# A change to a kernel

A Trainium2 kernel in Tile. Each change is traced through the code before it is run; then its result is given, and at the end why.

## The inputs

From the reference program:

~~~python
D_MODEL = 1024
BATCH = 1
SEQ = 512
DEPTH = 1
CHUNK = 64
Q_BLOCK = 128
FOX_HEADS = 8
FOX_HEAD_DIM = 64
FOX_WIDTH = FOX_HEADS * FOX_HEAD_DIM
MLSTM_HEADS = 4
MLSTM_INNER = D_MODEL
MLSTM_V_DIM = MLSTM_INNER // MLSTM_HEADS
MLSTM_QK_DIM = MLSTM_V_DIM // 2
CONV_WIDTH = 4
D_FF = -(-(8 * D_MODEL) // (3 * 256)) * 256
FOX_FORGET_BIAS = 3.0
MLSTM_FORGET_BIAS = 3.0
LN_EPS = 1e-5
IN_SPLITS = (FOX_WIDTH, FOX_WIDTH, FOX_WIDTH, FOX_HEADS,
             MLSTM_INNER, MLSTM_INNER, MLSTM_HEADS, MLSTM_HEADS, MLSTM_INNER,
             D_MODEL, D_MODEL)
D_IN = sum(IN_SPLITS)
kernel_name = "hybrid_fox_mlstm_adaln_deepnorm_block"
_first_inputs = setup_inputs
_narrow_inputs = setup_inputs
~~~

The reference program's inputs, by name, type and shape:

~~~text
x: float32 [1, 512, 1024]
c: float32 [1, 1024]
w_ada: float32 [1, 1024, 6144]
b_ada: float32 [1, 6144]
w_in: float32 [1, 1024, 6672]
b_in: float32 [1, 6672]
conv_w: float32 [1, 4, 1024]
conv_b: float32 [1, 1024]
w_mq: float32 [1, 4, 256, 128]
w_mk: float32 [1, 4, 256, 128]
mh_norm_g: float32 [1, 1024]
w_pa: float32 [1, 512, 1024]
w_pb: float32 [1, 1024, 1024]
w_out: float32 [1, 1024, 1024]
ln1_g: float32 [1, 1024]
ln1_b: float32 [1, 1024]
w_ffn_in: float32 [1, 1024, 5632]
w_ffn_down: float32 [1, 2816, 1024]
ln2_g: float32 [1, 1024]
ln2_b: float32 [1, 1024]
~~~

## The kernel

This version passes the check below. Parts that the changes do not touch are left out, as marked.

~~~python
import math
from contextlib import ExitStack
import concourse.bass as bass
import concourse.tile as tile
from concourse import bass_utils, mybir
from concourse._compat import with_exitstack
F32 = mybir.dt.float32
F32R = mybir.dt.float32r
BF16 = mybir.dt.bfloat16
AF = mybir.ActivationFunctionType
ALU = mybir.AluOpType
PSUM = bass.MemoryType.PSUM
DRAM = bass.MemoryType.DRAM
P = 128
D = 1024
S = 512
KT = 8
TB = 4
DFF = 2816
FT = DFF // P
NH = 8
MH = 4
QK_OFF = {"fq": 0, "fk": 512, "mu": 1544, "mo": 3600, "ga": 4624, "gb": 5648}
FM_BIAS = {"fq": 0, "fk": 4, "mu": 8, "mo": 16, "ga": 24, "gb": 32}
GV = 528
GVH = 264
EPS = 1e-5
# ... lines 28 to 34 stand in the diff
    out = [("start", k) for k in range(KT)]
    out += [("gv", j) for j in range(4)]
    def mu(h):
        return [("mu", 2 * h), ("mu", 2 * h + 1)]
    def mvqk(h):
        return [("mv", 2 * h), ("mv", 2 * h + 1), ("mqk", h)]
    out += mvqk(0)
    out += [("fq", 2), ("fk", 2)]
    out += mu(1) + mvqk(1)
# ... lines 44 to 57 left out
    out += [("wo", k) for k in range(KT)]
    for f in range(FT):
        out += [("fg", f), ("fu", f)]
    for q in range(4):
        out += [("dn", q * 6 + j) for j in range(6)]
    return out
def chunk_width(key):
    n, i = key
    if n == "start":
        return len(START) * P
    if n == "gv":
        return 2 * GV
    if n == "mqk":
        return 512
    if n == "pa":
        return 512
    if n == "dn" and i % 6 == 5:
# ... lines 75 to 81 stand in the diff
    V, A, G, T = nc.vector, nc.scalar, nc.gpsimd, nc.tensor
    const = ctx.enter_context(tc.tile_pool(name="const", bufs=1))
    dram = ctx.enter_context(tc.tile_pool(name="dram", bufs=1, space=DRAM))
# ... lines 85 to 103 stand in the diff
    conv_b = colt[:, 120:128]
# ... lines 105 to 111 stand in the diff
    o = 0
    for key in PLAN:
        offs[key] = o
# ... lines 115 to 124 stand in the diff
        st["dma"] = nc.sync.dma_start(raw[:, :w], wpk[offs[key]:offs[key] + P * w].rearrange("(p w) -> p w", p=P))
# ... lines 126 to 136 stand in the diff
            emit_chunk(st["n"])
            st["n"] += 1
    def get(key, ahead=AHEAD):
        prefetch(key, ahead)
        return st["tiles"].pop(key)
    def mm3(ps, lhs, rhs, first, last, pin=False):
        lh, ll = lhs
        rh, rl = rhs
        m = T.matmul(ps, lh, rh, start=first, stop=False)
        if pin:
            tc.keep_in_program_order(m)
        T.matmul(ps, lh, rl, start=False, stop=False)
        T.matmul(ps, ll, rh, start=False, stop=last)
    def split(hi, lo, src):
# ... lines 151 to 160 stand in the diff
        V.bn_aggr(mv, stt)
        rs = small.tile([P, 1], F32, tag="lnrs", name="lnrs")
        V.tensor_scalar(rs, mv[:, 1:2], EPS, None, ALU.add)
        G.tensor_tensor(rs, rs, mhalf, ALU.pow)
        return mv[:, 0:1], rs
    def nmr(mu_, rs):
        t = small.tile([P, 1], F32, tag="nmr", name="nmr")
        V.tensor_scalar(t, mu_, rs, -1.0, ALU.mult, ALU.mult)
        return t
    def after(ins, prev):
        tc.add_manual_dep(ins.ins, prev.ins.name, mybir.DependencyInfo(mybir.DependencyClass.NoSync, mybir.DependencyReason.DATA), reason="issue order")
        return ins
    def scope(**kw):
        e = ExitStack()
        return e, e.enter_context(tc.tile_pool(**kw))
    h_s, hp = scope(name="hp", bufs=1)
    hhi = hp.tile([P, KT, S], F32R, name="hhi")
    hlo = hp.tile([P, KT, S], F32R, name="hlo")
# ... lines 179 to 184 stand in the diff
    def s_tile(name):
        return ps.tile([P, S], F32, tag="s", name=name)
    def tr_tile(name):
        return ps.tile([P, S], F32, tag="tr", name=name)
    def o_tile(name):
        return ps.tile([P, S], F32, tag="o", name=name)
    rot = {"i": 0}
# ... lines 192 to 198 stand in the diff
        e = bg["e"]
        bg["e"] += 1
        pool = xs if e < 16 and e % 4 >= 2 else adap
        wt = pool.tile([P, VW], F32, tag="adaw", name=f"adaw{e}", bufs=2)[:, 0:D]
        tc.keep_in_program_order(nc.sync.dma_start(wt, wada[e]))
        return e, wt
    def ada_reduce(e, wt, pin=False):
        t = small.tile([P, 1], F32, tag="adas", name=f"adas{e}")
        r_ = V.tensor_tensor_reduce(wt, wt, cb, 1.0, 0.0, ALU.mult, ALU.add, t)
# ... lines 208 to 213 stand in the diff
    ks = {}
    qs = {}
    mup = {}
    def evac_fm(name, b, ps):
        bc = FM_BIAS[name] + b
        bias = b_in[:, bc:bc + 1]
        halves = (slice(0, 64), slice(64, 128))
        if name == "fq":
            for hh in range(2):
                own, oth = halves[hh], halves[1 - hh]
                th = fox.tile([P, S], F32R, tag=f"qh{hh}", name=f"qh{hh}_{b}")
                tl = fox.tile([P, S], F32R, tag=f"ql{hh}", name=f"ql{hh}_{b}")
                A.activation(th[own, :], ps[own, :], AF.Identity, bias=bias[own])
                V.scalar_tensor_tensor(tl[own, :], ps[own, :], bias[own], th[own, :].bitcast(F32), ALU.add, ALU.subtract)
                nc.gpsimd.dma_start(th[oth, :], th[own, :])
                nc.gpsimd.dma_start(tl[oth, :], tl[own, :])
                qs[2 * b + hh] = (th, tl)
        elif name == "fk":
            for hh in range(2):
                own, oth = halves[hh], halves[1 - hh]
                t = fox.tile([P, S], F32R, tag=f"k{hh}", name=f"k{hh}_{b}")
                A.activation(t[own, :], ps[own, :], AF.Identity, bias=bias[own])
                V.scalar_tensor_tensor(t[oth, :], ps[own, :], bias[own], t[own, :].bitcast(F32), ALU.add, ALU.subtract)
                ks[2 * b + hh] = t
        elif name == "mu":
            t = mla.tile([P, S + 3], F32, tag="mup", name=f"mup{b}", bufs=3)
            G.memset(t[:, 0:3], 0.0)
            A.activation(t[:, 3:], ps, AF.Identity, bias=b_in[:, bc:bc + 1])
            mup[b] = t
        elif name == "mo":
# ... lines 244 to 247 left out
            A.activation(t, ps, AF.Tanh, bias=halfc[:, bc:bc + 1], scale=0.5)
            V.tensor_scalar(t, t, 1.0, halfc[:, 40 + b:41 + b], ALU.add, ALU.mult)
            return t
    xs_s, xs = scope(name="xs", bufs=4)
    crow = xs.tile([1, D], F32, name="crow", bufs=1)
    nc.sync.dma_start(crow, c.rearrange("(a d) -> a d", a=1))
    xts = []
    for tb in range(TB):
        xt = xs.tile([P, D], F32, tag="xt", name=f"xt{tb}")
        tc.keep_in_program_order(nc.sync.dma_start(xt, x[tb * P:(tb + 1) * P, :]))
        xts.append(xt)
    aw = [ada_load(), ada_load()]
    tc.keep_in_program_order(nc.sync.dma_start(colt, cols))
    for hf in range(2):
        s_ = slice(hf * S, hf * S + S)
# ... lines 263 to 301 stand in the diff
    V.tensor_scalar(halfc[:, 0:40], b_in, 0.5, None, ALU.mult)
    V.tensor_scalar(halfc[:, 40:48], mh_g, 0.5, None, ALU.mult)
# ... lines 304 to 309 stand in the diff
        return hhi[:, k, sl], hlo[:, k, sl]
    def gemm_fm(name, b):
        hi, lo = get((name, b))
        if name in ("ga", "gb") and b > 1:
            for _ in range(3):
                ada_block()
        ps = acc_tile(f"{name}{b}")
        for k in range(KT):
            s_ = slice(k * P, (k + 1) * P)
            mm3(ps, (hi[:, s_], lo[:, s_]), hk(k), k == 0, k == KT - 1)
            if k in (3, KT - 1):
# ... lines 321 to 324 left out
    def fill(n):
        while n > 0 and queue:
            try:
                next(queue[0])
                n -= 1
            except StopIteration:
                queue.pop(0)
    def drain():
        fill(10 ** 6)
    gvt = [fox.tile([P, GVH], F32, tag="pT", name=f"gvt{i}") for i in range(2)]
    for i in range(2):
        after(nc.sync.dma_start(gvt[i], gvb[i * GVH:(i + 1) * GVH].partition_broadcast(P)), st["dma"])
    mvt = {0: fox.tile([P, S], F32, tag="mvt", name="mvt0", bufs=1)}
    after(nc.sync.dma_start(mvt[0], mvb[0:S].partition_broadcast(P)), st["dma"])
    gpre = fox.tile([P, TB, 16], F32, name="gpre", bufs=1)
    v = fox.tile([P, TB, 512], F32, tag="v", name="v", bufs=1)
    gvw = [get(("gv", j), ahead=0) for j in range(4)]
    gv_bank = (acc_tile, acc_tile, s_tile, s_tile, acc_tile, acc_tile, o_tile, o_tile)
    def gv_half(hf, *tbs_):
        pg = {tb: gv_bank[hf * TB + tb](f"gv{hf}{tb}") for tb in tbs_}
        for j in range(4):
            hi, lo = gvw[j]
# ... lines 347 to 350 left out
        for tb in tbs_:
# ... lines 352 to 356 left out
    for tb in range(TB):
# ... lines 358 to 363 left out
    A.activation(g1_, g1_, AF.Exp, scale=-1.0)
    gate_act = A.activation(g1_, g1_, AF.Ln, bias=1.0)
    V.scalar_tensor_tensor(lf, gpre[:, :, 0:12], 0.0, g1_, ALU.min, ALU.subtract)
    for tb in range(2, TB):
# ... lines 368 to 381 left out
    for tb in range(TB):
# ... lines 383 to 391 left out
    for tb in range(TB):
# ... lines 393 to 395 left out
    A.activation(em, em, AF.Exp, scale=-1.0)
    nM = fox.tile([4, S], F32, tag="pT", name="nM")
# ... lines 398 to 400 left out
    def conv(b):
# ... lines 402 to 407 left out
        A.activation(th, xc, AF.Tanh, scale=0.5)
# ... lines 409 to 411 left out
        hi = mla.tile([P, S], F32R, tag="uhi", name=f"uhi{b}")
        lo = mla.tile([P, S], F32R, tag="ulo", name=f"ulo{b}")
# ... lines 414 to 424 left out
        A.activation(t, gemm_done.pop((name, f)), AF.Tanh, bias=halfc[:, bc:bc + 1], scale=0.5)
# ... lines 426 to 437 left out
    def prep(h):
# ... lines 439 to 443 left out
        for tb in range(TB):
            ps = acc_tile(f"mv{h}_{tb}")
            for k in range(KT):
                hi, lo = (w0, w1)[k // 4]
                s_ = slice((k % 4) * 256, (k % 4) * 256 + 256)
                mm3(ps[:, :256], hk(k, slice(tb * P, (tb + 1) * P)), (hi[:, s_], lo[:, s_]), k == 0, k == KT - 1)
            vt = mla.tile([P, 256], F32, tag="th", name=f"vt{h}_{tb}", bufs=1)
            V.tensor_tensor(vt, ps[:, :256], mvt[h // 2][:, (h % 2) * 256:(h % 2) * 256 + 256], ALU.add)
            split(vh[:, tb, 0:256], vl[:, tb, 0:256], vt)
            yield
        vx[h] = (vh, vl)
        hi, lo = get(("mqk", h))
        for i, dst in ((0, mq), (1, mk)):
            ps = acc_tile(f"mqk{h}_{i}")
            for k in range(2):
                s_ = slice((i * 2 + k) * P, (i * 2 + k + 1) * P)
                uh, ul = us[2 * h + k]
                mm3(ps, (hi[:, s_], lo[:, s_]), (uh, ul), k == 0, k == 1)
            t = mla.tile([P, S], F32, tag=f"qk{i}", name=f"qk{i}_{h}")
            A.copy(t, ps)
            dst[h] = t
        yield
    def fox_scores(h):
        fb = fox.tile([P, S], F32, tag="fb", name=f"fb{h}")
        nc.scalar.dma_start(fb, rowd[4 + h:5 + h, :].rearrange("a s -> (a s)").partition_broadcast(P))
        qh, ql = qs[h]
        kt = ks[h]
        Ps = []
        for qb in range(TB):
            n = (qb + 1) * P
            m = max(n, 256)
            ps = s_tile(f"fs{h}_{qb}")
            T.matmul(ps[:, :m], qh[:, qb * P:n], kt[:, :m], start=True, stop=False)
            T.matmul(ps[:, :m], ql[:, qb * P:n], kt[:, :m], start=False, stop=False)
            T.matmul(ps[:, qb * P:n], identb, maskb, start=False, stop=True)
            L = fox.tile([P, n], F32, tag=f"L{qb}", name=f"L{h}_{qb}")
            mx = small.tile([P, 1], F32, tag="mx", name=f"mx{h}_{qb}")
            V.tensor_tensor_reduce(L, ps[:, :n], fb[:, :n], -0.125, 3.0e38, ALU.add, ALU.min, mx)
            sm = small.tile([P, 1], F32, tag="sm", name=f"sm{h}_{qb}")
            A.activation(L, L, AF.Exp, bias=mx, scale=-1.0, accum_out=sm)
            V.reciprocal(sm, sm)
# ... lines 485 to 524 stand in the diff
    hm = hmp.tile([P, KT, S], F32, name="hm")
    mlb_s, mlb = scope(name="mlb", bufs=2, side="right")
    mvt[1] = mlb.tile([P, S], F32, tag="mvt", name="mvt1", bufs=1)
    nc.sync.dma_start(mvt[1], mvb[S:D].partition_broadcast(P))
    SSC = 0.25 * 128 ** -0.5
    def ml_scores(h):
        nb = mlb.tile([P, S], F32, tag="nb", name=f"nb{h}")
        nc.scalar.dma_start(nb, rowd[h:h + 1, :].rearrange("a s -> (a s)").partition_broadcast(P))
        Ws = []
        for j in range(TB):
            n = S - j * P
            E = mlb.tile([P, n], F32, tag="E", name=f"E{h}_{j}")
            A.activation(E, nb[:, j * P:], AF.Exp, bias=gc[:, j, h:h + 1])
            G.affine_select(out=E[:, 0:P], in_=E[:, 0:P], pattern=[[1, P]], compare_op=ALU.is_ge, fill=0.0, base=0, channel_multiplier=-1)
            ps = s_tile(f"ms{h}_{j}")
            T.matmul(ps[:, :n], mk[h][:, j * P:(j + 1) * P], mq[h][:, j * P:], start=True, stop=True)
            V.scalar_tensor_tensor(E, ps[:, :n], SSC, E, ALU.mult, ALU.mult)
            Eh = mlb.tile([P, n], F32R, tag=f"Eh{j}", name=f"Eh{h}_{j}")
            El = mlb.tile([P, n], F32R, tag=f"El{j}", name=f"El{h}_{j}")
            split(Eh, El, E)
            Ws.append((Eh, El))
        return Ws
    def ml_num(h, tb, Ws):
        po = o_tile(f"mn{h}_{tb}")
        for j in range(tb + 1):
            s_ = slice((tb - j) * P, (tb - j + 1) * P)
            mm3(po[:, 0:258], [w[:, s_] for w in Ws[j]], [t[:, j, :] for t in vx[h]], j == 0, j == tb)
        stt = small.tile([P, 6], F32, tag="mst", name=f"mst{h}_{tb}")
        V.bn_stats(stt, po[:, 0:256])
        mv = small.tile([P, 2], F32, tag="mmv", name=f"mmv{h}_{tb}")
        V.bn_aggr(mv, stt)
        r = small.tile([P, 2], F32, tag="mr", name=f"mr{h}_{tb}")
        V.tensor_scalar(r[:, 0:1], po[:, 256:257], -1.0, em[:, tb, h:h + 1], ALU.mult, ALU.max)
        V.tensor_tensor(r[:, 0:1], po[:, 256:257], r[:, 0:1], ALU.max)
# ... lines 559 to 569 left out
    for h in range(MH):
        while h not in mk:
# ... lines 572 to 576 left out
        for tb in range(TB):
            fill(1)
            nxt = ml_num(h, tb + 1, Ws) if tb + 1 < TB else None
# ... lines 580 to 586 left out
        for i in range(2):
            b = 2 * h + i
            V.tensor_tensor(hm[:, b, :], tr[i], mot.pop(b), ALU.mult)
    drain()
    mlb_s.close()
    hml_s, hml = scope(name="hml", bufs=1, side="right")
    hmhi = [hml.tile([P, S], F32R, name=f"hmhi{b}") for b in range(KT)]
    hmlo = [hml.tile([P, S], F32R, name=f"hmlo{b}") for b in range(KT)]
    for b in range(KT):
        split(hmhi[b], hmlo[b], hm[:, b, :])
    def pb_block(f):
        pb = s_tile(f"pb{f}")
        hi, lo = get(("pb", f))
        for k in range(KT):
            s_ = slice(k * P, (k + 1) * P)
            mm3(pb, (hi[:, s_], lo[:, s_]), (hmhi[k], hmlo[k]), k == 0, k == KT - 1)
        tb_ = tbs.pop(f)
        V.scalar_tensor_tensor(tb_, tb_, 1.0, pb, ALU.add, ALU.mult)
        yt = tb_ if f > 0 else hml.tile([P, S], F32, tag="gb", name="y0", bufs=2)
        V.tensor_tensor(yt, tb_, tas.pop(f), ALU.add)
        return yt
    for f in range(KT):
        if f > 0:
            queue.extend([gate_unit("ga", f), gate_unit("gb", f)])
            drain()
        pa = s_tile(f"pa{f}")
        hi, lo = get(("pa", f))
        for k in range(4):
            s_ = slice(k * P, (k + 1) * P)
            mm3(pa, (hi[:, s_], lo[:, s_]), (atthi[:, k, :], attlo[:, k, :]), k == 0, k == 3)
        V.scalar_tensor_tensor(tas[f], tas[f], 1.0, pa, ALU.add, ALU.mult)
        if f > 0:
            yt = pb_block(f - 1)
# ... lines 620 to 625 stand in the diff
    split(yhi[:, KT - 1, :], ylo[:, KT - 1, :], pb_block(KT - 1))
    while bg["e"] < 48:
        ada_block()
    V.tensor_scalar(sc2p, mods[:, 24:32], 1.0, None, ALU.add)
    V.tensor_scalar(mods[:, 16:24], mods[:, 16:24], 0.5, None, ALU.mult)
    grow = dram.tile([2, 8, P], F32, name="grow")
    for i, c0 in ((0, 16), (1, 40)):
        pg = tr_tile(f"pg{i}")
        T.transpose(pg[0:8, 0:P], mods[:, c0:c0 + 8], ident)
        gt = small.tile([8, P], F32, tag="gt", name=f"gt{i}", bufs=1)
        V.tensor_copy(gt, pg[0:8, 0:P])
        nc.sync.dma_start(grow[i], gt)
    hml_s.close()
    hm_s.close()
    mix_s.close()
    x1_s, x1p = scope(name="x1p", bufs=1, side="right")
    xz = [x1p.tile([P, D], F32, name=f"xz{tb}") for tb in range(TB)]
# ... lines 643 to 648 stand in the diff
    ws = [get(("wo", k), ahead=0) for k in range(4)]
    nc.sync.dma_start(g1b, grow[0].rearrange("a b -> (a b)").partition_broadcast(P))
    nc.sync.dma_start(xz[0], x[0:P, :])
    ws += [get(("wo", k), ahead=0) for k in range(4, KT)]
    after(nc.sync.dma_start(l1g, lnp[0].partition_broadcast(P)), st["dma"])
    after(nc.sync.dma_start(l1b, lnp[1].partition_broadcast(P)), st["dma"])
    for tb in range(1, TB):
        after(nc.sync.dma_start(xz[tb], x[tb * P:(tb + 1) * P, :]), st["dma"])
    zst = [small.tile([P, 2, 6], F32, tag="zst", name=f"zst{tb}") for tb in range(TB)]
    def resid1(tb, half, ps):
        s_ = slice(half * S, half * S + S)
        t = lnq.tile([P, S], F32, tag="zt", name=f"zt{half}{tb}", bufs=2)
        V.tensor_tensor(t, ps, g1b[:, s_], ALU.mult)
        V.scalar_tensor_tensor(xz[tb][:, s_], xz[tb][:, s_], ALPHA, t, ALU.mult, ALU.add)
        V.bn_stats(zst[tb][:, half, :], xz[tb][:, s_])
    def wo_mm(ps, half, k, tb, first, last, pin):
        hi, lo = ws[k]
        s_ = slice(half * S, half * S + S)
        ts_ = slice(tb * P, (tb + 1) * P)
        mm3(ps, (yhi[:, k, ts_], ylo[:, k, ts_]), (hi[:, s_], lo[:, s_]), first, last, pin)
    wops, seen = {}, {}
    def wo_seg(half, tb, ks_):
        if (half, tb) not in wops:
            wops[(half, tb)] = acc2(f"wo{half}{tb}")
        for k in ks_:
            n = seen.get((half, tb), 0)
            wo_mm(wops[(half, tb)], half, k, tb, n == 0, n == KT - 1, k == ks_[0])
            seen[(half, tb)] = n + 1
    xhs = {}
    def ln1_a(tb):
        mu_, rs = ln_finish(zst[tb])
        V.scalar_tensor_tensor(xz[tb], xz[tb], mu_, l1g, ALU.subtract, ALU.mult)
        V.scalar_tensor_tensor(xz[tb], xz[tb], rs, l1b, ALU.mult, ALU.add)
        mu_, rs = ln_finish(ln_stats(xz[tb]))
        xh = lnq.tile([P, D], F32, tag="xh", name=f"xh{tb}")
        A.activation(xh, xz[tb], AF.Identity, bias=nmr(mu_, rs), scale=rs)
        xhs[tb] = xh
# ... lines 686 to 692 stand in the diff
                T.transpose(pt[:, i * P:(i + 1) * P], xh[:, (g * 4 + i) * P:(g * 4 + i + 1) * P], ident)
            for i in range(4):
                d = g * 4 + i
                s_ = slice(i * P, (i + 1) * P)
                sh, sc = mods[:, 32 + d:33 + d], sc2p[:, d:d + 1]
                A.activation(h32[:, d, :] if tb < TB - 1 else hhi[:, d, ts_], pt[:, s_], AF.Identity, bias=sh, scale=sc)
                if tb == TB - 1:
# ... lines 700 to 708 stand in the diff
    wo_seg(0, 1, lo4)
    wo_seg(0, 0, hi4)
    resid1(0, 0, wops[(0, 0)])
    wo_seg(1, 0, hi4)
    resid1(0, 1, wops[(1, 0)])
    ln1_a(0)
    wo_seg(0, 1, hi4)
    resid1(1, 0, wops[(0, 1)])
    wo_seg(1, 1, all8)
    resid1(1, 1, wops[(1, 1)])
    ln1_a(1)
    wo_seg(0, 2, all8)
    resid1(2, 0, wops[(0, 2)])
    ln1_b(0)
    wo_seg(1, 2, all8)
    resid1(2, 1, wops[(1, 2)])
    ln1_a(2)
    wo_seg(0, 3, lo4)
# ... lines 727 to 791 stand in the diff
        s_ = slice((k % 4) * 256, (k % 4) * 256 + 256)
        ts_ = slice(tb * P, (tb + 1) * P)
# ... lines 794 to 800 stand in the diff
    for q in range(4):
        pss = [acc2(f"dn{q}{tb}") for tb in range(TB)]
        kl = FT if q < 3 else 8
# ... lines 804 to 809 stand in the diff
            ws = [get(("dn", q * 6 + j), ahead=0) for j in range(2, 6)]
        for tb in range(TB):
            for k in range(kl, FT):
                dn_mm(pss[tb], k, tb, ws[k // 4 - 2])
            resid2(tb, q, pss[tb])
            if q < 3:
                continue
            mu_, rs = ln_finish(dst_[tb])
            for hf in range(2):
                s_ = slice(hf * S, hf * S + S)
                V.scalar_tensor_tensor(xz[tb][:, s_], xz[tb][:, s_], mu_, l2g[:, s_], ALU.subtract, ALU.mult)
                V.scalar_tensor_tensor(xz[tb][:, s_], xz[tb][:, s_], rs, l2b[:, s_], ALU.mult, ALU.add)
                nc.sync.dma_start(out[tb * P:(tb + 1) * P, s_], xz[tb][:, s_])
    f_s.close()
    a_s.close()
    x1_s.close()
def _layout(inp):
# ... lines 827 to 836 left out
    def chunk(key):
        n, i = key
        if n == "start":
            return np.concatenate([w_in[i * P:(i + 1) * P, QK_OFF[m] + b * P:QK_OFF[m] + (b + 1) * P] for m, b in START], axis=1)
        if n == "gv":
            return rows(wgv, 2 * i, 2 * i + 2, 0, GV)
        if n in QK_OFF:
            return fm(w_in, QK_OFF[n] + i * P)
        if n == "mv":
            c0 = 2568 + (i // 2) * 256
            return rows(w_in, (i % 2) * 4, (i % 2) * 4 + 4, c0, c0 + 256)
        if n == "mqk":
            return np.concatenate([fm(f["w_mq"][i], 0), fm(f["w_mk"][i], 0)], axis=1)
        if n == "pa":
            return fm(f["w_pa"], i * P)
        if n == "pb":
            return fm(f["w_pb"], i * P)
        if n == "wo":
            return rows(f["w_out"], i, i + 1, 0, D)
        if n == "fg":
            return fm(f["w_ffn_in"], i * P)
        if n == "fu":
            return fm(f["w_ffn_in"], DFF + i * P)
        q, j = divmod(i, 6)
        return rows(f["w_ffn_down"], 4 * j, min(4 * j + 4, FT), q * 256, q * 256 + 256)
    parts = []
    for key in PLAN:
# ... lines 864 to 866 left out
    wpk = np.concatenate(parts)
    order = [b for k in range(8) for b in (8 + k, k)] + list(range(16, 24)) + list(range(32, 40)) + list(range(24, 32)) + list(range(40, 48))
# ... lines 869 to 882 left out
def kernel(**inputs):
# ... lines 884 to 888 left out
    for name in _INS:
        a = np.ascontiguousarray(laid[name])
        arrays[f"in_{name}_dram"] = a
        args.append(nc.dram_tensor(f"in_{name}_dram", a.shape, mybir.dt.from_np(a.dtype), kind="ExternalInput").ap())
    args.append(nc.dram_tensor("out_0_dram", (S, D), F32, kind="ExternalOutput").ap())
# ... lines 894 to 897 left out
~~~

## The check

Each version is built for the chip and then run in the instruction-level simulator with its race detector on. The run must end, and the outputs must be finite and agree with the reference within bounds. A version can fail by a data race, a semaphore race, a deadlock, NaN or inf, wrong values, a read of memory that it has not written, or a refusal by the build. The simulator fills memory that was never written with NaN and refuses most reads of bytes that still belong to an earlier tile. Tile gives a tile its slot at its first write; tiles of one tag take their slots in the order in which the code first writes them, while other ready work may be reordered; a deadlock over slots is found when the kernel is built.

## Change 1, to the kernel above

~~~diff
--- before.py
+++ after.py
@@ -28,7 +28,7 @@
 ALPHA = 2.0 ** 0.25
 NEG = -1.0e30
 CW = 1056
-WW = 1064
+CS = 1088
 VW = TB * 258
 START = [("mu", 0), ("mu", 1), ("fq", 0), ("fk", 0), ("fq", 1), ("fk", 1)]
 def plan():
@@ -75,7 +75,8 @@
         return 512
     return 1024
 PLAN = plan()
-POOL_LO = [("start", k) for k in range(KT)] + [("fg", 0), ("fu", 0), ("fg", 1), ("fu", 1)]
+POOL_LO = [("start", 0)]
+LATE_LO = [(n, f) for f in range(3) for n in ("fg", "fu")]
 @with_exitstack
 def block_kernel(ctx, tc, x, c, wada, wpk, cols, gvb, mvb, lnp, out):
     nc = tc.nc
@@ -85,19 +86,12 @@
     ident = const.tile([P, P], F32, name="ident")
     G.memset(ident, 0.0)
     G.affine_select(out=ident, in_=ident, pattern=[[-1, P]], compare_op=ALU.not_equal, fill=1.0, base=0, channel_multiplier=1)
-    tri = const.tile([P, P], F32, name="tri")
-    G.memset(tri, 1.0)
-    G.affine_select(out=tri, in_=tri, pattern=[[1, P]], compare_op=ALU.is_ge, fill=0.0, base=0, channel_multiplier=-1)
     ones = const.tile([P, P], F32, name="ones")
     G.memset(ones, 1.0)
-    identb = const.tile([P, P], BF16, name="identb")
-    G.tensor_copy(identb, ident)
-    maskb = const.tile([P, P], BF16, name="maskb")
-    G.memset(maskb, 0.0)
-    G.affine_select(out=maskb, in_=maskb, pattern=[[-1, P]], compare_op=ALU.is_ge, fill=NEG, base=0, channel_multiplier=1)
     mhalf = const.tile([P, 1], F32, name="mhalf")
     G.memset(mhalf, -0.5)
     colt = const.tile([P, cols.shape[1]], F32, name="colt")
+    const.tile([P, 32], F32, name="padC")
     b_ada = colt[:, 0:48]
     b_in = colt[:, 48:88]
     conv_w = colt[:, 88:120]
@@ -105,7 +99,6 @@
     mh_g = colt[:, 128:136]
     halfc = const.tile([P, 48], F32, name="halfc")
     mods = const.tile([P, 48], F32, name="mods")
-    sc1p = const.tile([P, 8], F32, name="sc1p")
     sc2p = const.tile([P, 8], F32, name="sc2p")
     stp = ctx.enter_context(tc.tile_pool(name="stp", bufs=4))
     offs = {}
@@ -115,10 +108,14 @@
         o += P * chunk_width(key)
     st = {"n": 0, "tiles": {}, "resident": {}}
     AHEAD = 3
+    def w_off(key):
+        if key[0] in ("gv", "mv") or key in (("fg", 0), ("fu", 0), ("fg", 1), ("fu", 1)):
+            return 0
+        return 16
     def emit_chunk(i):
         key = PLAN[i]
         w = chunk_width(key)
-        if key in (("wo", 6), ("wo", 7)):
+        if key in (("wo", 6), ("wo", 7), ("fu", 1), ("fg", 2)):
             raw = adap.tile([P, VW], F32, tag="adaw", name=f"raw{i}", bufs=2)
         else:
             raw = stp.tile([P, CW], F32, tag="raw", name=f"raw{i}", bufs=3)
@@ -126,11 +123,20 @@
         if key in st["resident"]:
             hi, lo = st["resident"][key]
         else:
-            hi = stp.tile([P, WW], F32R, tag="whi", name=f"whi{i}")
-            lo = stp.tile([P, WW], F32R, tag="wlo", name=f"wlo{i}")
+            hi, lo = (stp.tile([P, CS], F32R, tag=t_, name=f"{t_}{i}")[:, w_off(key):w_off(key) + w] for t_ in ("whi", "wlo"))
         st["hi"] = A.copy(hi[:, :w], raw[:, :w])
-        (G if key in POOL_LO else V).tensor_tensor(lo[:, :w], raw[:, :w], hi[:, :w].bitcast(F32), ALU.subtract)
+        if key in LATE_LO:
+            late.append((lo[:, :w], raw[:, :w], hi[:, :w]))
+        else:
+            (G if key in POOL_LO else V).tensor_tensor(lo[:, :w], raw[:, :w], hi[:, :w].bitcast(F32), ALU.subtract)
         st["tiles"][key] = (hi, lo)
+    late = []
+    def late_lo(n, prev=None):
+        for _ in range(n):
+            lo, raw, hi = late.pop(0)
+            r_ = V.tensor_tensor(lo, raw, hi.bitcast(F32), ALU.subtract)
+            if prev is not None:
+                after(r_, prev)
     def prefetch(key, ahead):
         i = PLAN.index(key)
         while st["n"] < min(len(PLAN), i + 1 + ahead):
@@ -151,10 +157,11 @@
         A.copy(hi, src)
         V.tensor_tensor(lo, src, hi.bitcast(F32), ALU.subtract)
     small = ctx.enter_context(tc.tile_pool(name="small", bufs=4))
+    small.tile([P, 32], F32, name="padS", bufs=1)
     def ln_stats(src):
         stt = small.tile([P, 2, 6], F32, tag="lnst", name="lnst")
         for h in range(2):
-            V.bn_stats(stt[:, h, :], src[:, h * 512:(h + 1) * 512])
+            st["bn"] = V.bn_stats(stt[:, h, :], src[:, h * 512:(h + 1) * 512])
         return stt
     def ln_finish(stt):
         mv = small.tile([P, 2], F32, tag="lnmv", name="lnmv")
@@ -179,6 +186,7 @@
     mix_s, mix = scope(name="mix", bufs=1, side="right")
     atthi = mix.tile([P, 4, S], F32R, name="atthi")
     attlo = mix.tile([P, 4, S], F32R, name="attlo")
+    mix.tile([P, 16], F32, name="padM")
     ps = ctx.enter_context(tc.tile_pool(name="ps", bufs=2, space=PSUM))
     def acc_tile(name):
         return ps.tile([P, S], F32, tag="acc", name=name)
@@ -192,7 +200,7 @@
     def acc2(name):
         rot["i"] += 1
         return (acc_tile, s_tile, o_tile)[rot["i"] % 3](name)
-    cb = const.tile([P, D], F32, name="cb")
+    cb = mix.tile([P, D], F32, name="cb")
     bg = {"e": 0}
     ada_s, adap = scope(name="ada", bufs=2)
     def ada_load():
@@ -208,6 +216,12 @@
         if pin:
             tc.keep_in_program_order(r_)
         V.tensor_tensor(mods[:, e:e + 1], t, b_ada[:, e:e + 1], ALU.add)
+    def ada_pair(*loads):
+        t = small.tile([P, 2], F32, tag="adap", name=f"adap{loads[0][0]}", bufs=2)
+        for j, (_, wt) in enumerate(loads):
+            V.tensor_tensor_reduce(wt, wt, cb, 1.0, 0.0, ALU.mult, ALU.add, t[:, j:j + 1])
+        e = loads[0][0]
+        V.tensor_tensor(mods[:, e:e + 2], t, b_ada[:, e:e + 2], ALU.add)
     def ada_block():
         if bg["e"] < 48:
             ada_reduce(*ada_load())
@@ -263,39 +277,38 @@
         pc = tr_tile(f"pc{hf}")
         T.matmul(pc, ones[0:1, :], crow[:, s_], start=True, stop=True)
         A.activation(cb[:, s_], pc, AF.Silu)
+    G.tensor_scalar(b_ada[:, 0:16:2], b_ada[:, 0:16:2], 1.0, None, ALU.add)
     for tb in range(TB):
         xt = xts[tb]
-        mu_, rs = ln_finish(ln_stats(xt))
-        if tb == 3:
-            ada_reduce(*aw[0], True)
-        if tb == 1:
-            V.tensor_scalar(xt, xt, mu_, rs, ALU.subtract, ALU.mult)
-        else:
-            tc.keep_in_program_order(A.activation(xt, xt, AF.Identity, bias=nmr(mu_, rs), scale=rs))
-    ada_reduce(*aw[1], True)
+        mv = small.tile([P, 2], F32, tag="lnmv", name=f"xmv{tb}")
+        V.bn_aggr(mv, ln_stats(xt))
+        rs = small.tile([P, 1], F32, tag="lnrs", name=f"xrs{tb}")
+        G.tensor_scalar(rs, mv[:, 1:2], EPS, None, ALU.add)
+        pw = G.tensor_tensor(rs, rs, mhalf, ALU.pow)
+        nm = small.tile([P, 1], F32, tag="nmr", name=f"xnm{tb}")
+        G.tensor_scalar(nm, mv[:, 0:1], rs, -1.0, ALU.mult, ALU.mult)
+        tc.keep_in_program_order(A.activation(xt, xt, AF.Identity, bias=nm, scale=rs))
     accs = [(acc_tile, s_tile, o_tile)[i // 2](f"st_{n}{b}") for i, (n, b) in enumerate(START)]
     def xtr(k):
         pt = tr_tile(f"xtr{k}")
         for tb in range(TB):
             T.transpose(pt[:, tb * P:(tb + 1) * P], xts[tb][:, k * P:(k + 1) * P], ident)
         return pt
+    ada_pair(*aw)
     pts = [xtr(0)]
     for k in range(KT):
         if k > 0:
-            ada_block()
-            ada_block()
+            ada_pair(ada_load(), ada_load())
         hi, lo = get(("start", k), ahead=0)
         if k + 1 < KT:
             pts.append(xtr(k + 1))
         pt = pts[k]
-        V.tensor_scalar(sc1p[:, k:k + 1], mods[:, 2 * k:2 * k + 1], 1.0, None, ALU.add)
-        A.activation(hhi[:, k, :], pt, AF.Identity, bias=mods[:, 2 * k + 1:2 * k + 2], scale=sc1p[:, k:k + 1])
+        sc, sh = mods[:, 2 * k:2 * k + 1], mods[:, 2 * k + 1:2 * k + 2]
+        A.activation(hhi[:, k, :], pt, AF.Identity, bias=sh, scale=sc)
         ht = xs.tile([P, S], F32, tag="ht", name=f"ht{k}", bufs=2)
-        ht0 = A.activation(ht, pt, AF.Identity, bias=mods[:, 2 * k + 1:2 * k + 2], scale=sc1p[:, k:k + 1])
+        A.activation(ht, pt, AF.Identity, bias=sh, scale=sc)
         V.tensor_tensor(hlo[:, k, :], ht, hhi[:, k, :].bitcast(F32), ALU.subtract)
         prefetch(("start", k), 1 if k < KT - 1 else 3)
-        if k == 0:
-            after(st["hi"], ht0)
         for i in range(len(START)):
             s_ = slice(i * P, (i + 1) * P)
             mm3(accs[i], (hi[:, s_], lo[:, s_]), (hhi[:, k, :], hlo[:, k, :]), k == 0, k == KT - 1)
@@ -304,6 +317,14 @@
     xs_s.close()
     mla_s, mla = scope(name="mla", bufs=2)
     fox_s, fox = scope(name="fox", bufs=2, side="right")
+    tri = fox.tile([P, P], F32, name="tri", bufs=1)
+    G.memset(tri, 1.0)
+    G.affine_select(out=tri, in_=tri, pattern=[[1, P]], compare_op=ALU.is_ge, fill=0.0, base=0, channel_multiplier=-1)
+    identb = fox.tile([P, P], BF16, name="identb", bufs=1)
+    G.tensor_copy(identb, ident)
+    maskb = fox.tile([P, P], BF16, name="maskb", bufs=1)
+    G.memset(maskb, 0.0)
+    G.affine_select(out=maskb, in_=maskb, pattern=[[-1, P]], compare_op=ALU.is_ge, fill=NEG, base=0, channel_multiplier=1)
     for i, (n, b) in enumerate(START):
         evac_fm(n, b, accs[i])
     def hk(k, sl=slice(0, S)):
@@ -485,40 +506,41 @@
             A.activation(L, L, AF.Copy, scale=sm)
             Ps.append(L)
         return Ps
-    def fox_out(h, Ps, po):
-        hh = h % 2
+    def fox_out(p, Ps, po):
         for kb in range(TB):
             n = S - kb * P
-            pt = tr_tile(f"ft{h}_{kb}")
-            for qb in range(kb, TB):
-                T.transpose(pt[:, (qb - kb) * P:(qb - kb + 1) * P], Ps[qb][:, kb * P:(kb + 1) * P], ident)
-            pT = fox.tile([P, S], F32, tag="pT", name=f"pT{h}_{kb}")
-            A.copy(pT[:, :n], pt[:, :n])
-            if kb == 1:
+            pTs = {}
+            for hh in (1, 0):
+                h = 2 * p + hh
+                pt = tr_tile(f"ft{h}_{kb}")
+                for qb in range(kb, TB):
+                    T.transpose(pt[:, (qb - kb) * P:(qb - kb + 1) * P], Ps[hh][qb][:, kb * P:(kb + 1) * P], ident)
+                pT = fox.tile([P, S], F32, tag="pT", name=f"pT{h}_{kb}")
+                A.copy(pT[:, :n], pt[:, :n])
+                pTs[hh] = pT
+            if kb in (0, 2):
                 fill(1)
-            T.matmul(po[hh * 64:(hh + 1) * 64, kb * P:S], v[:, kb, h * 64:(h + 1) * 64], pT[:, :n], start=kb == 0, stop=kb == TB - 1)
+            for hh in range(2):
+                h = 2 * p + hh
+                m = T.matmul(po[hh * 64:(hh + 1) * 64, kb * P:S], v[:, kb, h * 64:(h + 1) * 64], pTs[hh][:, :n], start=kb == 0, stop=kb == TB - 1)
+                if hh:
+                    tc.keep_in_program_order(m)
     mot = {}
     queue += [prep_u(0), prep(0), fm_unit("fq", 2), fm_unit("fk", 2), prep_u(1), prep(1)]
     queue += [fm_unit("fq", 3), fm_unit("fk", 3), prep_u(2), fm_unit("mo", 0), fm_unit("mo", 1), fm_unit("mu", 6), fm_unit("mu", 7)]
     fill(2)
-    pend = fox_scores(0)
-    po = None
-    for h in range(NH):
+    for p in range(NH // 2):
+        Ps = []
+        for h in (2 * p, 2 * p + 1):
+            while h not in ks:
+                fill(1)
+            Ps.append(fox_scores(h))
+            fill(1)
         fill(1)
-        nxt = None
-        if h + 1 < NH:
-            while h + 1 not in ks:
-                fill(1)
-            nxt = fox_scores(h + 1)
-        fill(1)
-        if h % 2 == 0:
-            po = o_tile(f"fo{h}")
-        fox_out(h, pend, po)
-        if h % 2:
-            p = h // 2
-            A.copy(atthi[:, p, :], po)
-            V.tensor_tensor(attlo[:, p, :], po, atthi[:, p, :].bitcast(F32), ALU.subtract)
-        pend = nxt
+        po = o_tile(f"fo{p}")
+        fox_out(p, Ps, po)
+        A.copy(atthi[:, p, :], po)
+        V.tensor_tensor(attlo[:, p, :], po, atthi[:, p, :].bitcast(F32), ALU.subtract)
     drain()
     fox_s.close()
     hm_s, hmp = scope(name="hmp", bufs=1, side="right")
@@ -620,6 +642,7 @@
             if f == 1:
                 mla_s.close()
                 y_s, yp = scope(name="yp", bufs=1)
+                yp.tile([P, 48], F32, name="padY")
                 yhi = yp.tile([P, KT, S], F32R, name="yhi")
                 ylo = yp.tile([P, KT, S], F32R, name="ylo")
             split(yhi[:, f - 1, :], ylo[:, f - 1, :], yt)
@@ -643,6 +666,7 @@
     ln_s, lnq = scope(name="lnq", bufs=1, side="right")
     for k in range(4, KT):
         st["resident"][("wo", k)] = tuple(lnq.tile([P, D], F32R, tag=f"wr{n}{k}", name=f"wo{n}{k}") for n in ("h", "l"))
+    lnq.tile([P, 16], F32, name="padL")
     g1b = lnq.tile([P, D], F32, name="g1b")
     l1g = lnq.tile([P, D], F32, name="l1g")
     l1b = lnq.tile([P, D], F32, name="l1b")
@@ -686,7 +710,8 @@
     def ln1_b(tb):
         xh = xhs.pop(tb)
         ts_ = slice(tb * P, (tb + 1) * P)
-        h32 = lnq.tile([P, KT, P], F32, tag="h32", name=f"h32{tb}")
+        h32 = lnq.tile([P, KT, P], F32, tag="h32" if tb < 3 else "wrh6", name=f"h32{tb}", bufs=3 if tb < 3 else 1)
+        h32s[tb] = h32
         for g in range(2):
             pt = tr_tile(f"h2t{tb}{g}")
             for i in range(4):
@@ -700,9 +725,24 @@
                     V.tensor_scalar(h32[:, d, :], pt[:, s_], sc, sh, ALU.mult, ALU.add)
             if tb == TB - 1:
                 ds_ = slice(g * 4, g * 4 + 4)
-                V.tensor_tensor(hlo[:, ds_, ts_], h32[:, ds_, :], hhi[:, ds_, ts_].bitcast(F32), ALU.subtract)
+                st["hlo3"] = V.tensor_tensor(hlo[:, ds_, ts_], h32[:, ds_, :], hhi[:, ds_, ts_].bitcast(F32), ALU.subtract)
         if tb < TB - 1:
             split(hhi[:, :, ts_], hlo[:, :, ts_], h32)
+    h32s = {}
+    def build_t(a, b):
+        ts_ = slice(a * P, (a + 1) * P)
+        b11, b21 = h32s[a][:, 0:4, :], h32s[a][:, 4:8, :]
+        b12, b22 = h32s[b][:, 0:4, :], h32s[b][:, 4:8, :]
+        tt = [stp.tile([P, CW], F32, tag="raw", name=f"tt{i}_{a}", bufs=3) for i in range(2)]
+        t = [tt[i // 2][:, (i % 2) * S:(i % 2) * S + S].rearrange("p (k t) -> p k t", k=4) for i in range(4)]
+        t0 = V.tensor_tensor(t[0], b11, b12, ALU.subtract)
+        after(t0, st["hlo3"])
+        V.scalar_tensor_tensor(t[1], b22, -1.0, t[0], ALU.mult, ALU.subtract)
+        V.tensor_tensor(t[2], b22, b12, ALU.subtract)
+        V.scalar_tensor_tensor(t[3], b21, -1.0, t[1], ALU.mult, ALU.subtract)
+        for i in range(4):
+            A.copy(thi[:, i, :, ts_], t[i])
+            V.tensor_tensor(tlo[:, i, :, ts_], t[i], thi[:, i, :, ts_].bitcast(F32), ALU.subtract)
     lo4, hi4, all8 = range(4), range(4, KT), range(KT)
     wo_seg(0, 0, lo4)
     wo_seg(1, 0, lo4)
@@ -727,65 +767,167 @@
     ln1_b(1)
     wo_seg(1, 3, lo4)
     NF0 = 3
-    first = []
     for k, key in enumerate((("fg", 2), ("fu", 2))):
         st["resident"][key] = tuple(lnq.tile([P, D], F32R, tag=f"wr{n}{4 + k}", name=f"f{n}{k}") for n in ("h", "l"))
-    for f in range(NF0):
-        with tc.high_priority():
-            w_ = get(("fg", f), ahead=0), get(("fu", f), ahead=0)
-        first.append((*w_, acc2(f"fg{f}"), acc2(f"fu{f}")))
+    with tc.high_priority():
+        fw = [get(key, ahead=0) for key in LATE_LO[:5]]
     wo_seg(0, 3, hi4)
     resid1(3, 0, wops[(0, 3)])
     wo_seg(1, 3, hi4)
     resid1(3, 1, wops[(1, 3)])
     ln1_a(3)
+    late_lo(1)
+    fw.append(get(("fu", 2), ahead=0))
+    first = [(fw[2 * f], fw[2 * f + 1], acc2(f"fg{f}"), acc2(f"fu{f}")) for f in range(NF0)]
     def ffn_mm(ps, w, sl, pin=False, ks_=range(KT)):
         hi, lo = w
         for k in ks_:
             s_ = slice(k * P, (k + 1) * P)
             mm3(ps[:, sl], (hi[:, s_], lo[:, s_]), hk(k, sl), k == 0, k == KT - 1, pin and k == ks_[0])
-    for f, (wg, wu, pg, pu) in enumerate(first):
-        ffn_mm(pg, wg, slice(0, 256), True, lo4)
-        if f == 2:
-            ln1_b(3)
-        ffn_mm(pg, wg, slice(0, 256), True, hi4)
-        ffn_mm(pu, wu, slice(0, 256), True)
-        if f == 0:
-            ln1_b(2)
+    raws = {}
+    def chunk(n, f, half):
+        o_ = offs[(n, f)]
+        return wpk[o_:o_ + P * D].rearrange("(p w) -> p w", p=P)[:, half * S:half * S + S]
+    def load_pair(f):
+        if f >= FT:
+            return
+        g = stp.tile([P, CW], F32, tag="raw", name=f"rawg{f}", bufs=3)[:, 0:D]
+        nc.sync.dma_start(g, wpk[offs[("fg", f)]:offs[("fg", f)] + P * D].rearrange("(p w) -> p w", p=P))
+        w = tp.tile([P, 3 * S], F32, tag="raw", name=f"raws{f}", bufs=2)
+        s1, s3, u2 = (w[:, i * S:(i + 1) * S] for i in range(3))
+        for d in (s1, s3):
+            nc.sync.dma_start(d, chunk("fu", f, 0))
+        nc.sync.dma_start(u2, chunk("fu", f, 1))
+        nc.gpsimd.dma_start(s1, chunk("fu", f, 1), accum_op=ALU.add)
+        nc.gpsimd.dma_start(s3, chunk("fg", f, 0), accum_op=ALU.add)
+        raws[f] = (g, w)
+    def ffn_pass(f, i):
+        for w, p_ in ((first[f][0], first[f][2]), (first[f][1], first[f][3])):
+            for k in range(KT):
+                m = T.matmul(p_[:, 0:256], w[i // 2][:, k * P:(k + 1) * P], hk(k, slice(0, 256))[i % 2], start=i == 0 and k == 0, stop=i == 2 and k == KT - 1)
+                if k == 0:
+                    tc.keep_in_program_order(m)
+    ffn_pass(0, 0)
+    ffn_pass(1, 0)
+    late_lo(1)
+    ffn_pass(0, 1)
+    ln1_b(2)
+    ffn_pass(1, 1)
+    late_lo(2, st["bn"])
+    ffn_pass(0, 2)
+    ffn_pass(2, 0)
+    ffn_pass(1, 2)
+    ln1_b(3)
+    late_lo(2, st["bn"])
+    ffn_pass(2, 1)
+    ffn_pass(2, 2)
+    y_s.close()
+    ada_s.close()
+    tp_s, tp = scope(name="tp", bufs=1)
+    thi = tp.tile([P, 4, 4, 256], F32R, name="thi")
+    tlo = tp.tile([P, 4, 4, 256], F32R, name="tlo")
+    build_t(0, 2)
+    build_t(1, 3)
+    load_pair(NF0)
+    load_pair(NF0 + 1)
     for wg, wu, pg, pu in first:
         ffn_mm(pg, wg, slice(256, 512))
         ffn_mm(pu, wu, slice(256, 512))
     ln_s.close()
-    y_s.close()
-    ada_s.close()
+    NHI = NF0
     a_s, ap_ = scope(name="ap", bufs=1, side="right")
-    ahi = [ap_.tile([P, S], F32R, name=f"ahi{f}") for f in range(FT)]
-    alo = [ap_.tile([P, S], F32R, name=f"alo{f}") for f in range(FT)]
+    ahi, alo = ([ap_.tile([P, S], F32R, name=f"a{n}{f}") for f in range(NHI)] for n in ("h", "l"))
+    ap_.tile([P, 32], F32, name="padA")
+    af = {f: ap_.tile([P, S], F32, name=f"af{f}") for f in range(NHI, FT)}
     ft_s, ftp = scope(name="ftp", bufs=2)
-    def ffn_out(f, pg, pu):
-        t = ftp.tile([P, S], F32, tag="sg", name=f"sg{f}")
+    for f, (_, _, pg, pu) in enumerate(first):
+        t = ftp.tile([P, 7, 256], F32, tag="r", name=f"at{f}", bufs=1).rearrange("p a t -> p (a t)")[:, 0:S]
         A.activation(t, pg, AF.Silu)
         V.tensor_tensor(t, t, pu, ALU.mult)
         split(ahi[f], alo[f], t)
-    for f, (_, _, pg, pu) in enumerate(first):
-        ffn_out(f, pg, pu)
+    HB = 256
+    def unit_src(f, u):
+        g, w = raws[f]
+        if u == "g":
+            return g
+        if u == "s13":
+            return w[:, 0:D]
+        if u == "u2":
+            return w[:, D:]
+        t = ftp.tile([P, D], F32, tag="s24", name=f"s24_{f}", bufs=1)
+        V.tensor_tensor(t[:, 0:S], w[:, 0:S], g[:, 0:S], ALU.add)
+        V.tensor_tensor(t[:, S:], t[:, 0:S], g[:, S:], ALU.add)
+        return t
+    order = []
     for f in range(NF0, FT):
-        wg = get(("fg", f))
-        pg = acc2(f"fg{f}")
-        ffn_mm(pg, wg, slice(0, S))
-        wu = get(("fu", f))
-        pu = acc2(f"fu{f}")
-        ffn_mm(pu, wu, slice(0, S))
-        ffn_out(f, pg, pu)
+        three = [(f, "g"), (f, "s13"), (f, "s24")]
+        order += ([] if (f - NF0) % 2 else three) + [(f, "u2")] + (three if (f - NF0) % 2 else [])
+    made, un = {}, {"n": 0, "tile": 0, "t": None}
+    def make_units(tile):
+        while un["n"] < len(order):
+            f, u = order[un["n"]]
+            second = u == "u2" and (f - NF0) % 2 == 1
+            if not second and un["tile"] > tile + 3:
+                return
+            un["n"] += 1
+            if not second:
+                un["t"] = [stp.tile([P, CS], F32R, tag=t_, name=f"{t_}u{un['n']}") for t_ in ("whi", "wlo")]
+                un["tile"] += 1
+            s_ = slice(S, D) if second else slice(0, S if u == "u2" else D)
+            hi, lo = (t_[:, s_] for t_ in un["t"])
+            split(hi, lo, unit_src(f, u))
+            made[(f, u)] = (hi, lo, un["tile"] - 1)
+    def prod(f, u, half, b, ps):
+        if (f, u) not in made:
+            make_units(un["tile"] - 3)
+        hi, lo, tile = made[(f, u)]
+        make_units(tile)
+        for k in range(4):
+            s_ = slice(half * S + k * P, half * S + (k + 1) * P)
+            if b[0] == "t":
+                r = [t_[:, int(b[1]) - 1, k, :] for t_ in (thi, tlo)]
+            else:
+                kk, ts_ = (int(b[1]) - 1) * 4 + k, slice((int(b[2]) - 1) * HB, int(b[2]) * HB)
+                r = hk(kk, ts_)
+            mm3(ps, (hi[:, s_], lo[:, s_]), r, k == 0, k == 3, k == 0)
+    for f in range(NF0, FT):
+        b1, b26, b57, b34 = s_tile(f"p1_{f}"), acc_tile(f"p26_{f}"), o_tile(f"p57_{f}"), tr_tile(f"p34_{f}")
+        h1, h2 = slice(0, HB), slice(HB, S)
+        r = ftp.tile([P, 7, HB], F32, tag="r", name=f"r{f}", bufs=1)
+        p1 = ftp.tile([P, 1, HB], F32, tag="p1", name=f"p1s{f}")
+        prods = {"g": [(0, "b11", b1[:, h1]), (1, "b21", b26[:, h1])],
+                 "s13": [(0, "t1", b57[:, h1]), (1, "t3", b57[:, h2])],
+                 "s24": [(0, "t2", b26[:, h2]), (1, "b22", b34[:, h1])],
+                 "u2": [(0, "t4", b34[:, h2])]}
+        def two(ps):
+            return ps.rearrange("p (a t) -> p a t", a=2)
+        for u in ("g", "s13", "s24", "u2") if (f - NF0) % 2 == 0 else ("u2", "g", "s13", "s24"):
+            for half, b, ps_ in prods[u]:
+                prod(f, u, half, b, ps_)
+                if b == "b11":
+                    A.copy(p1[:, 0, :], ps_)
+        V.tensor_tensor(r[:, 0:3:2, :], two(b26), p1.to_broadcast([P, 2, HB]), ALU.add)
+        V.tensor_tensor(r[:, 3:5, :], two(b57), r[:, 2:3, :].to_broadcast([P, 2, HB]), ALU.add)
+        V.tensor_tensor(r[:, 1:6:4, :], two(b34), r[:, 3:5, :], ALU.add)
+        V.tensor_tensor(r[:, 6, :], b57[:, h1], r[:, 4, :], ALU.add)
+        A.activation(r[:, 0:2, :], r[:, 0:2, :], AF.Silu)
+        V.scalar_tensor_tensor(two(af[f]), r[:, 5:7, :], -1.0, r[:, 0:2, :], ALU.mult, ALU.mult)
+        load_pair(f + 2)
+    st["n"] = PLAN.index(("dn", 0))
+    prefetch(("dn", 0), AHEAD)
     ft_s.close()
+    tp_s.close()
     h_s.close()
     f_s, fin = scope(name="fin", bufs=1)
+    fin.tile([P, 48], F32, name="padF")
     g2b = fin.tile([P, D], F32, name="g2b")
     l2g = fin.tile([P, D], F32, name="l2g")
     l2b = fin.tile([P, D], F32, name="l2b")
     nc.sync.dma_start(g2b, grow[1].rearrange("a b -> (a b)").partition_broadcast(P))
     nc.sync.dma_start(l2g, lnp[2].partition_broadcast(P))
     nc.sync.dma_start(l2b, lnp[3].partition_broadcast(P))
+    for n, l in (("h", ahi), ("l", alo)):
+        l += [fin.tile([P, S], F32R, name=f"a{n}{f}") for f in range(NHI, FT)]
     dst_ = [fin.tile([P, 4, 6], F32, name=f"dst{tb}") for tb in range(TB)]
     def dn_mm(ps, k, tb, w):
         hi, lo = w
@@ -794,7 +936,7 @@
         mm3(ps[:, 0:256], (ahi[k][:, ts_], alo[k][:, ts_]), (hi[:, s_], lo[:, s_]), k == 0, k == FT - 1)
     def resid2(tb, q, ps):
         s_ = slice(q * 256, q * 256 + 256)
-        t = fin.tile([P, 256], F32, tag="zt", name=f"dzt{q}{tb}", bufs=4)
+        t = fin.tile([P, 256], F32, tag="zt", name=f"dzt{q}{tb}", bufs=2)
         V.tensor_tensor(t, ps[:, 0:256], g2b[:, s_], ALU.mult)
         V.scalar_tensor_tensor(xz[tb][:, s_], xz[tb][:, s_], ALPHA, t, ALU.mult, ALU.add)
         V.bn_stats(dst_[tb][:, q, :], xz[tb][:, s_])
@@ -804,6 +946,9 @@
         for k in range(kl):
             if k % 4 == 0:
                 w = get(("dn", q * 6 + k // 4))
+            if q == 0:
+                for f in (range(NHI, 8) if k == 0 else range(k + 7, min(k + 8, FT))):
+                    split(ahi[f], alo[f], af[f])
             for tb in range(TB):
                 dn_mm(pss[tb], k, tb, w)
         if q == 3:
~~~

### Trace

1. Hunks in order.
 - `CS = 1088` replaces `WW` for the whi/wlo tiles.
 - `POOL_LO` shrinks; `LATE_LO` names fg0, fu0, fg1, fu1, fg2, fu2.
 - const loses tri, identb, maskb and sc1p, gains padC; cb moves to mix.
 - `w_off` offsets views; raws of fu1 and fg2 go to `adaw`; `late_lo` defers lo writes.
 - `padS`, `padM`, `padY`, `padL`, `padA`, `padF`; `st["bn"]`.
 - `ada_pair`; `b_ada[:, 0:16:2]` gets +1; the x layer norm moves to GpSimd and ScalarE.
 - tri and the masks move to fox; fox heads run in pairs.
 - h32 gets 3 slots plus tag `wrh6`; `build_t`.
 - The first FFN blocks run by passes; the rest run as seven half products; new pool tp, changed contents in ap, ftp, fin; dn splits `af` on the way.

2. Views. Does a shifted view overrun its tile? gv: offset 0, 1056 wide; mv: 0+1024; others at most 16+1024=1040. All are at most 1088.

3. Modulation. Is +1 lost or doubled? `order` interleaves 8+k, k, so scale lies in even columns; the removed line also added 1 to `mods[:, 2 * k:2 * k + 1]`. `b_ada` is changed after the `colt` load and before `ada_pair(*aw)`. Blocks e=0..15 are covered by aw plus 7 pairs. Pairs alternate adap (0,1), xs (2,3), adap (4,5), each with 2 slots, reduced before reuse. Later blocks use columns 16 up and see no +1. The last code that can read cb, `while bg["e"] < 48`, precedes `mix_s.close()`.

4. GpSimd layer norm. Operands mv, rs, nm and mhalf are SBUF, legal for that engine. Each chained op stays on its own partitions, so no other Q7 core's bytes are read. The xt scaling reads rs and nm after both are written.

5. Fox pairs. Two heads hold L0..L3: tag bufs 2, so exactly two. The next pair's L tiles wait for transposes already emitted. Per kb there are two tr tiles and two pT tiles, both with 2 slots. One o bank takes two open groups, hh=0 on partitions 0–63 and hh=1 on 64–127. Does hh=1's start wipe hh=0's bits? The Trainium skill's PSUM page puts the zero region at bank × written quadrants, so quadrants 0–1 and 2–3 are independent. tri, identb and maskb are written before the printed reads in `fox_scores`; tri's own reads are in left-out lines. `while h not in ks` still forces the fk units in time, and fills are rarer than before (5 per pair against 6), so q slots are not claimed earlier.

6. Late lo. raw (3 slots): fg0, fu0, fg1; adaw (2): fu1, fg2. `late_lo(1)` reads fg0's raw, then fu2 takes that slot. Calls total 1+1+2+2=6. `ffn_pass(0, 2)` and `(1, 2)` come after 4 calls, when fg0, fu0, fg1 and fu1 lo exist; `(2, 2)` comes after 6. No lo is read before its write, and `ada_s.close()` follows all of them. The whi slots hold fg0, fu0, fg1, fu1, which is 4; wo0–3 finish at `wo_seg(1, 3, lo4)`, printed before the gets. fg2 and fu2 wait for wo4 and wo5, whose final matmuls depend on neither.

7. Passes. i=0: hi·hi, i=1: hi·lo, i=2: lo·hi, start at i=0, k=0. Six `acc2` tiles take two each of acc, s and o, so groups never share a bank while open. The 256:512 groups start after the first halves end; the bits clear but data stays. Could the pinned matmuls cycle with `after(r_, prev)`? The named bn_stats lies in `ln1_a(3)`, fed by wo matmuls emitted before the passes. The passes read tokens 0:256 only, so they read nothing that `ln1_b(2)` or `ln1_b(3)` writes.

8. `build_t`. h32 of blocks 0, 1, 2 stays in three slots; block 3 sits in wrh6, 4096 bytes like wo6's tile, free after wo. All eight d rows are written. With X=−u0, Y=−u1 as the lower row: t1=b11−b12=−T1, t2=−b22−t1=−T2, t3=b22−b12=T3, t4=−b21−t2=T4. `build_t(0, 2)` and `(1, 3)` fill columns 0:128 and 128:256.

9. Weights. s1=u0+u1=−S1; s3=u0+g0=S3; s2=s1+g0=−S2; s4=s2+g1=S4; u2=−A22. So products are P1, P2, P5, P7, P6, P3 and −P4. Combination: r0=P2+P1, r2=P6+P1, r3=P5+r2, r4=P7+r2, r1=P3+r3, r5=−P4+r4, r6=P5+r4. These are gate left, gate right, −up left, −up right. `-1.0` in the last op undoes the sign. The identity holds.

10. Does a signless `accum_op` DMA race with the plain load? s1 and s3 are loaded by SP, then accumulated by GpSimd, same bytes. The DMA page says an accumulate beside another access must wait on its semaphore. Both name the same tile, and Tile tracks write after write and inserts waits. Accumulate on GpSimd without a cast is legal by that page.

11. Unit slots. Tile 0 g3, 1 s13, 2 s24, 3 u2 of 3 and 4, 4 g4, 5, 6, 7 g5. `un["tile"] > tile + 3` allows tile..tile+3, four slots. g5 is made while tile 4 (f=4) is consumed, after `load_pair(5)` at the end of f=3. Middle: f=5's g (tile 7) makes tile 10, holding u2 of 5 and 6; `load_pair(6)` ran at the end of f=4. Last: f=21 has index 18, even, and its u2 stands alone in 0:S. rawg needs at most three slots and raws two; f's units are all read before `load_pair(f + 2)`.

12. PSUM per f: s, acc, o, tr, one tile each. The two groups in each of the acc, o and tr banks run one after the other, in both unit orders. Every VectorE op has at most one PSUM input; `r` and `p1` are SBUF.

13. dn. k=0 splits f=3..7; k=1 splits 8; k=14 splits 21; k=15 gives an empty range. `dn_mm` at k reads a tile split by then. `ahi` has indices 0..2 from ap and 3..21 from fin.

14. Space in dn, bytes, tiles rounded to 32: stp 3·4224+8·4352=47488; x1p 16384; ap 12288+128+38912=51328; fin 192+12288+77824+384+2048=92736; const about 2144 (if colt has 136 columns); printed small tags about 2368. Sum 212448, against about 208 KiB. Small tags in left-out lines could take the few hundred bytes that remain, so this is open but not shown to overflow. At `build_t`: 52000+hp 32768+tp 45056+x1p 16384+lnq 65600=211808. In the main FFN: 52000+32768+45056+16384+51328+13312=210848.

15. Stacks. y and ada close before tp opens; ft, tp, h close in reverse order; on the right ln closes before ap opens. `st["n"]` jumps to dn0, so skipped fg and fu chunks are not emitted twice.

16. Weighing. No printed line gives a certain fault. The riskiest new access is the accumulate into s1 and s3, closed by Tile's write-after-write tracking on tile `w`. What remains is the tight dn space total. A pass is forecast, with the build's space check the next likeliest outcome.

Verdict before the run: it passes the check (chance of passing: 77 in 100).

### Result

The version passed the check.

## Why change 1 passed

A near version deadlocked:

~~~text
DeadlockException: Deadlock detected!
Tile raws5_5599 (needed by I-5600, InstDMACopy from kernel.py::797) is waiting for a slot of tag 'raw' of pool 'tp' (bufs=2); all of that tag's slots are held by raws3_5258, raws4_5266.
Tile h323_5158 (needed by I-5165, InstTensorScalarPtr from kernel.py::723) is waiting for a slot of tag 'h32' of pool 'lnq' (bufs=3); all of that tag's slots are held by h320_4818, h321_4900, h322_5071.
If the tiles on a line above must be live at the same time, raise bufs= for their tag or give some of them another tag.
  line 1037, in kernel: with tile.TileContext(nc, schedule_with_timeline_sim=True) as tc:
~~~

From that version to this one:

~~~diff
--- before.py
+++ after.py
@@ -132,8 +132,10 @@
         st["tiles"][key] = (hi, lo)
     late = []
-    def late_lo(n):
+    def late_lo(n, prev=None):
         for _ in range(n):
             lo, raw, hi = late.pop(0)
-            V.tensor_tensor(lo, raw, hi.bitcast(F32), ALU.subtract)
+            r_ = V.tensor_tensor(lo, raw, hi.bitcast(F32), ALU.subtract)
+            if prev is not None:
+                after(r_, prev)
     def prefetch(key, ahead):
         i = PLAN.index(key)
@@ -160,5 +162,5 @@
         stt = small.tile([P, 2, 6], F32, tag="lnst", name="lnst")
         for h in range(2):
-            V.bn_stats(stt[:, h, :], src[:, h * 512:(h + 1) * 512])
+            st["bn"] = V.bn_stats(stt[:, h, :], src[:, h * 512:(h + 1) * 512])
         return stt
     def ln_finish(stt):
@@ -709,5 +711,5 @@
         xh = xhs.pop(tb)
         ts_ = slice(tb * P, (tb + 1) * P)
-        h32 = lnq.tile([P, KT, P], F32, tag="h32", name=f"h32{tb}", bufs=3)
+        h32 = lnq.tile([P, KT, P], F32, tag="h32" if tb < 3 else "wrh6", name=f"h32{tb}", bufs=3 if tb < 3 else 1)
         h32s[tb] = h32
         for g in range(2):
@@ -812,10 +814,10 @@
     ln1_b(2)
     ffn_pass(1, 1)
-    late_lo(2)
+    late_lo(2, st["bn"])
     ffn_pass(0, 2)
     ffn_pass(2, 0)
     ffn_pass(1, 2)
     ln1_b(3)
-    late_lo(2)
+    late_lo(2, st["bn"])
     ffn_pass(2, 1)
     ffn_pass(2, 2)
~~~

The likeliest break was the slot for `h323`. `build_t(0, 2)` reads `h32s[0]` and `h32s[2]`, and `build_t(1, 3)` reads `h32s[1]` and `h32s[3]`, so the first three tiles stay live until those calls. In both versions `after(t0, st["hlo3"])` holds the first operation of `build_t` behind `st["hlo3"]`, and `st["hlo3"]` reads `h323`.

In the near version all four tiles used tag `h32` with bufs=3. `h323` needed a slot of `h320`, `h321` or `h322`; their release needed `build_t`; `build_t` waited for `h323`. The message shows this: `h323` waits, and the three slots are held by those tiles.

The passing version writes `"h32" if tb < 3 else "wrh6"`. `wrh6` held only `wo6`'s hi tile, also 4096 bytes. Its last reader, `wo_seg(1, 3, hi4)`, feeds `ln1_a(3)` and needs nothing from `build_t`, so the cycle is gone.

`raws5` waiting on `raws3` and `raws4` is likely a consequence: the splits that read `raws3` write `whi` and `wlo` slots still held by `fg0`, `fu0`, `fg1` and `fu1`, whose `slice(256, 512)` products read what `st["hlo3"]` writes. The `late_lo` edges do not touch this cycle; whether they are needed is not run.

The deciding rule, a slot freed only after its tile's last access (here the reads in `build_t`), fits the code's tags and the message.

On a chip. No chip run of this version is shown, and a pass in the simulator leaves that open.

The trace in hindsight. The forecast was right. Step 8 decided it: "block 3 sits in wrh6, 4096 bytes like wo6's tile, free after wo" is the line that matters. It never quoted `after(t0, st["hlo3"])`, so it did not say why a fourth `h32` slot is needed, and the last step named the accumulate DMA as the riskiest access instead.

The sums of step 14 recount to 212448, 211808 and 210848 bytes. Step 14 rested on left-out small tags, and step 5 left `tri`'s reads to left-out lines. The pass settles the space doubt for the build and, for the simulator only, the accumulate order.

To carry over. When a change makes earlier tiles of a tag live until a later consumer, and a manual edge puts that consumer after a write through a new tile of the same tag, count the slots: the new tile needs a slot that does not depend on that consumer.
